# A change to a kernel

A Trainium2 kernel in raw Bass. Each change is traced through the code before it is run; then its result is given, and at the end why.

## The inputs

From the reference program:

~~~python
D_MODEL = 1024
BATCH = 1
SEQ = 256
DEPTH = 2
DEC_BATCH = 8
DEC_SEQ = 1
PAST_LEN = 256
PAGE_SIZE = 128
D_POOL = D_MODEL // 2
POOL_WINDOWS = (2, 4, 8, 16)
POOL_GROUP = D_POOL // len(POOL_WINDOWS)
POOL_HIST = max(POOL_WINDOWS) - 1
D_CONV = D_MODEL // 2
CONV_WIDTH = 3
HEAD_DIM = 64
N_HEADS = D_MODEL // HEAD_DIM
N_KV = 4
GROUP = N_HEADS // N_KV
D_ATTN = N_HEADS * HEAD_DIM
D_KV = N_KV * HEAD_DIM
ROT_DIM = HEAD_DIM // 4
ROPE_THETA = 500000.0
CMP_LEN = 32
CMP_STRIDE = 16
SEL_LEN = 64
N_SEL = 8
WINDOW = 512
Q_BLOCK = 64
FORCE_SCORE = 1.0e4
LN_EPS = 1e-5
ALPHA = (2 * DEPTH) ** 0.25
BETA = (8 * DEPTH) ** -0.25
IN_SIZES = (D_POOL, D_POOL,
            D_CONV, D_CONV, D_CONV, D_CONV,
            D_ATTN, D_KV, D_KV, D_KV, D_KV, D_KV, D_KV, 3 * N_HEADS, D_ATTN,
            3 * D_MODEL)
D_IN = sum(IN_SIZES)
kernel_name = 'nsa_pool_conv_gated_hybrid_step'
~~~

The reference program's inputs, by name, type and shape:

~~~text
x_prompt: float32 [1, 256, 1024]
x_sample: float32 [8, 1, 1024]
cache_k_cmp: float32 [2, 20, 128, 4, 64]
cache_v_cmp: float32 [2, 20, 128, 4, 64]
cache_k_sel: float32 [2, 20, 128, 4, 64]
cache_v_sel: float32 [2, 20, 128, 4, 64]
page_table: int32 [8, 2]
state_k_win: float32 [2, 8, 256, 4, 64]
state_v_win: float32 [2, 8, 256, 4, 64]
state_pool: float32 [2, 8, 15, 512]
state_conv: float32 [2, 8, 2, 512]
w_in: float32 [2, 1024, 9776]
pool_w: float32 [2, 4, 128, 128]
pool_scale: float32 [2, 512]
conv_w: float32 [2, 3, 512]
cmp_pe: float32 [2, 2, 32, 64]
cmp_w: float32 [2, 2, 2048, 64]
proj_a: float32 [2, 512, 1024]
proj_b: float32 [2, 512, 1024]
proj_c: float32 [2, 1024, 1024]
w_out: float32 [2, 1024, 1024]
ln_g: float32 [2, 1024]
ln_b: float32 [2, 1024]
~~~

## The kernel

This version passes the check below. Parts that the changes do not touch are left out, as marked.

~~~python
from contextlib import ExitStack
import numpy as np
import concourse.bass as bass
from concourse import mybir
F32 = mybir.dt.float32
F32R = mybir.dt.float32r
BF16 = mybir.dt.bfloat16
I32 = mybir.dt.int32
ALU = mybir.AluOpType
ACT = mybir.ActivationFunctionType
AX_X = mybir.AxisListType.X
P = 128
DEPTH = 2
D_MODEL = 1024
SEQ = 256
NB = 8
T = SEQ + NB
PAST = 256
KEYS = PAST + 1
HD = 64
HEADS = 16
PAIRS = HEADS // 2
GP = 2
R = 4
CT = 16
TAPS = 32
CMP_CACHED = NB * 2 * 4 * P // 2
CMP_OWN = 2 * 4 * SEQ // 2
NC = 15
KT8 = D_MODEL // P
ALPHA = (2 * DEPTH) ** 0.25
EPS = 1e-5
QK = HD ** -0.5
MASKED = -1.0e30
FLOOR = -1.0e29
WINDOWS = (2, 4, 8, 16)
HIST = 15
KC, VC, KS, KW, VS, VW, Q, NG = 0, 2, 4, 6, 8, 10, 12, 20
PU, CB, CC, CX, PZ, CZ, AZ = 21, 25, 29, 33, 37, 41, 45
KEPT = 53
LATE = 38
Y_A_HI, Y_B_HI, Y_C_HI, M_HI = VS, CZ, KC, AZ
LATE_PV = 46
ROPED = [KS, KS + 1, KW, KW + 1] + list(range(Q, Q + 8))
RING = 5
PRM = {}
_at = 0
for _name, _n in (("pool_scale", 4), ("conv_w", 12), ("ln_g", 8), ("ln_b", 8), ("pe_k", CT), ("pe_v", CT),
                  ("pool_hist", 4 * NB * HIST), ("conv_hist", 4 * 2 * NB), ("pool_w", 4 * P)):
    PRM[_name] = (_at, _n)
    _at += _n
N_PRM = _at
CST = {}
_at = 0
for _name, _n in (("rope_c", T), ("rope_s", T), ("cmp_c", CT), ("cmp_s", CT), ("ident", P), ("perm", P),
                  ("causal", P), ("cmp_mask", 2 * CT), ("own_row", NB), ("own_head", 4 * P),
                  ("inv_count", 4 * CT), ("gate_head", HEADS), ("gate_type", 3),
                  ("own_pick", GP * 2 * HD)):
    CST[_name] = (_at, _n)
    _at += _n
N_CST = _at
ST_PP, ST_PS, ST_CP, ST_CS, N_ST = 0, 60, 540, 548, 612
def make_order():
    order = []
    for n in range(21):
        order.append(("dense", n))
        if n - 1 in ROPED:
            order.append(("rope", n - 1))
        if n in (9, 10):
            order.append(("cmp_swap", n - 9))
        if n == 13:
            order += [("v_rows", 0), ("v_rows", 1)]
        if n == 15:
            order.append(("v_new_in", 0))
        if n == 18:
            order.append(("v_new", 0))
    order += [("cmp_k", 0), ("gates", 0), ("cmp_v", 0), ("cmp_sum", 0), ("cmp_sum", 1), ("dense", 21),
              ("cmp_rope", 0), ("cmp_vrows", 0), ("dense", 22), ("cmp_scores", 0), ("dense", 23), ("cmp_soft", 0),
              ("dense", 24)]
    nxt = 25
    for p in range(PAIRS):
        order.append(("scores", p))
        if p == 0:
            order.append(("cmp_turn", 0))
        for g2 in range(2):
            u = 2 * p + g2
# ... lines 87 to 120 left out
POOL_AFTER = (1, 3, 4, 6, 7, 9, 10, 12)
GATE_RING = 3
Y_PARTS = [(CB, Y_B_HI, 4), (PU, Y_A_HI, 4)] + [(Q + 2 * n, Y_C_HI + 2 * n, 2) for n in range(4)]
ORDER = make_order()
_silu = [s for s in ORDER if s[0] == "silu" or s[0] == "dense" and s[1] >= AZ]
SIGMOIDS, SIGMOIDS_BEFORE = len(_silu), {s: n + 1 for n, s in enumerate(_silu)}
SLOTS_OF_STEP = {"dense": 1, "cmp_k": 1, "cmp_v": 1, "gate": 1, "merge": 2, "out": 1}
SLOT_OF, SLOTS = {}, 0
for _step in ORDER:
    if _step[0] in SLOTS_OF_STEP:
        SLOT_OF[_step] = SLOTS
        SLOTS += SLOTS_OF_STEP[_step[0]]
SLOT_CK, SLOT_CV = SLOT_OF["cmp_k", 0], SLOT_OF["cmp_v", 0]
SPLIT_SLOTS = [n for n in range(SLOTS) if not SLOT_CK <= n < SLOT_CV + 1]
SPLIT_NO = {n: d for d, n in enumerate(SPLIT_SLOTS)}
SPLITS = len(SPLIT_SLOTS)
HI_RING = 3
D0, D1, SA, SB, PT0, PT1, OT, MI = range(8)
def banks_of(step, i):
# ... lines 140 to 149 left out
    if step == "scores":
        return [SA, SB, MI]
    if step == "pv":
        return [OT]
    if step == "mix":
        return [(SA, SB, PT0, PT1)[i]]
    if step == "v_rows":
        return [(PT0, PT1)[i]]
    if step == "cmp_sum":
        return [(PT1, SA)[i]]
    if step == "one_scores":
        return [(SA, PT0)[i]]
    if step == "one_turn":
        return [(PT1, SB)[i]]
    if step == "one_pv":
        return [OT] if i else []
    return {"rope": [MI], "v_new": [SB], "cmp_swap": [MI], "cmp_k": [SA, SB], "gates": [MI],
            "cmp_v": [OT, PT0], "cmp_rope": [MI],
            "cmp_vrows": [SB], "cmp_scores": [SA], "cmp_turn": [PT0], "one_cmp_scores": [SB],
            "one_cmp_turn": [MI], "one_out": [MI]}.get(step, [])
def plan_fills():
    fill, total = {}, [0] * 8
    for step, i in ORDER:
        for j, b in enumerate(banks_of(step, i)):
            total[b] += 1
            fill[step, i, j] = (b, total[b])
    return fill, total
FILL, FILLS = plan_fills()
BY_SLOT = set(SLOTS_OF_STEP)
FILLED = [sum(1 for (s, i, j), (b, k) in FILL.items() if b == bank and s not in BY_SLOT) for bank in range(8)]
def filled_count(step, i, j):
    bank, k = FILL[step, i, j]
    return bank, sum(1 for (s, a, c), (b, m) in FILL.items() if b == bank and m <= k and s not in BY_SLOT)
def plan_splits():
    split = {}
    for step, i in ORDER:
        if step in SLOTS_OF_STEP and step not in ("cmp_k", "cmp_v"):
            used = [SPLIT_NO[SLOT_OF[step, i] + j] for j in range(SLOTS_OF_STEP[step])]
            split[step, i] = [d + 2 for d in used]
    for p in range(PAIRS):
        split["scores", p] = split.pop(("dense", 25 + 2 * p))
    split["out", KT8 - 2], split["out", KT8 - 1], split["norm", 0] = [], [SPLITS], [SPLITS + 1]
    return split
SPLIT_AT = plan_splits()
SLOTS_IN = [sum(1 for i in range(SLOTS) if i % RING == s) for s in range(RING)]
VECTOR_STEPS = 101
def trunk(nc, x_in, weights, params, consts, pages, kcmp, vcmp, ksel, vsel, kwin, vwin,
          y_out, kv_out, state_out, kwin_out, vwin_out):
    n_pool = kcmp.shape[1]
    with ExitStack() as ctx:
        def sb(name, shape, dt=F32):
            return ctx.enter_context(nc.sbuf_tensor(name, shape, dt))
        def sem(name):
            return ctx.enter_context(nc.semaphore(name))
        bank = [ctx.enter_context(nc.psum_tensor(f"bank{b}", [P, 512], F32)) for b in range(8)]
        def shared(name, shape, at, dt=F32R):
            return nc.alloc_sbuf_tensor_at(name, shape, dt, offset=at)
        x_hi = sb("x_hi", [P, KT8, T], F32R)
        x_lo = sb("x_lo", [P, KT8, T], F32R)
# ... lines 209 to 228 left out
        v_rows = sb("v_rows", [P, 2, 4 * P])
        v_new_c = sb("v_new_c", [P, GP, 2, NB])
        v_new = sb("v_new", [2 * NB, GP * P])
# ... lines 232 to 239 left out
        tmp = sb("tmp", [P, 3, 288])
# ... lines 241 to 259 left out
        NE = HIST + SEQ
# ... lines 261 to 267 left out
        zf = z[:, :, :].rearrange("p a t -> p (a t)")
# ... lines 269 to 281 left out
        def c(name):
            at, n = CST[name]
            return cst[:, at:at + n]
        def pr(name, i=0, n=None):
            at, size = PRM[name]
            return prm[:, at + i:at + i + (size if n is None else n)]
        ident, perm = c("ident"), c("perm")
# ... lines 289 to 294 left out
        win_k_landed, win_v_landed = sem("win_k_landed"), sem("win_v_landed")
        slots_done = sem("slots_done")
        x_ready = sem("x_ready")
        x_hi_ready = sem("x_hi_ready")
        w_hi_ready, w_lo_ready = sem("w_hi_ready"), sem("w_lo_ready")
        output_ready = sem("output_ready")
        scaled, residual = sem("scaled"), sem("residual")
        filled = [sem(f"bank{b}_filled") for b in range(8)]
        emptied = [sem(f"bank{b}_emptied") for b in range(8)]
        tables_ready = sem("tables_ready")
        vector_step = sem("vector_step")
        roped = sem("roped")
        cmp_in_ready = sem("cmp_in_ready")
        v_new_ready = sem("v_new_ready")
        gate_d_ready = sem("gate_d_ready")
        cmp_out_ready = sem("cmp_out_ready")
        kc_ready = sem("kc_ready")
        cmp_shifted, cmp_exped, cmp_probs = sem("cmp_shifted"), sem("cmp_exped"), sem("cmp_probs")
        max_ready, probs_ready = sem("max_ready"), sem("probs_ready")
        early_odd = sem("early_odd_scores")
        q_pad_clear, q_pad_ready = sem("q_pad_clear"), sem("q_pad_ready")
        k_new_ready = sem("k_new_ready")
        one_max_ready, one_exped, one_probs = sem("one_max_ready"), sem("one_exped"), sem("one_probs")
        sel_v_used = sem("sel_v_used")
        sigmoids = sem("sigmoids")
# ... lines 320 to 329 left out
        def split_weight(d):
            following, d = divmod(d, SPLITS)
            slot = SPLIT_SLOTS[d]
            return following, d, slot, slot % RING, d % HI_RING
        block = ctx.enter_context(nc.Block())
        def wait_slot(eng, l, step, i, j=None):
            s = SLOT_OF[step, i] + (SLOTS_OF_STEP[step] - 1 if j is None else j)
            eng.wait_ge(slots_done, l * SLOTS + RING + s + 1)
        def wait_filled(eng, l, step, i, j=0):
            b, k = filled_count(step, i, j)
            eng.wait_ge(filled[b], l * FILLED[b] + k)
        def wait_emptied(eng, l, step, i, j=0):
            b, k = FILL[step, i, j]
            eng.wait_ge(emptied[b], l * FILLS[b] + k)
        @block.sync
        def _(sp):
            def load(row, i):
                return sp.dma_start(ring[:, i % RING, :, :], weights[row].rearrange("a p (k n) -> (a p) k n", k=KT8)
                                    ).then_inc(landed[i % RING], 16)
            load(slice(0, 1), 0)
            for k in range(KT8 // 2):
                part = slice(2 * k, 2 * k + 2)
                sp.dma_start(m[:, part, :], x_in[:, part, :]).then_inc(x_loaded[k], 16)
                if k == 1:
                    load(slice(1, 2), 1)
            for l in range(DEPTH):
                for n in range(2, SLOTS + 2):
                    following, i = divmod(n, SLOTS)
                    if l + following == DEPTH:
                        continue
                    before = i - RING if i >= RING else max(j for j in range(SLOTS) if j % RING == i) - SLOTS
                    sp.wait_ge(slots_done, (l + following) * SLOTS + RING + before + 1)
                    load(bass.ds(l * SLOTS + n, 1), i)
                    if n == RING:
                        sp.wait_ge(x_ready, l * (KT8 // 2) + KT8 // 2)
                        sp.dma_start(prm[:, :], params[l]).then_inc(params_loaded, 16)
            for k in range(KT8 // 2):
                part = slice(2 * k, 2 * k + 2)
                sp.wait_ge(output_ready, k + 1)
                sp.dma_start(y_out[:, part, :], m[:, part, :]).then_inc(y_stored, 16)
            sp.wait_ge(y_stored, KT8 // 2 * 16)
        @block.gpsimd
        def _(pool):
            pool.dma_start(page[:, :], pages).then_inc(pages_loaded, 16)
            pool.memset(ones[:, :], 1.0 / D_MODEL)
            pool.memset(eps[:, :], EPS)
            for which in range(2):
                pool.memset((cache_a, cache_b)[which][:, CMP_CACHED + CMP_OWN // 2:CMP_CACHED + CMP_OWN], 0.0)
            for t in (kc_all, vc_all, kc_bd):
                dims = " ".join("abcd"[:len(t.shape) - 1])
                pool.memset(t[tuple(slice(None) for _ in t.shape)].rearrange(f"p {dims} -> p ({dims})"), 0.0)
            pool.memset(p_cmp[:, :], 0.0)
            pool.wait_ge(landed[RING - 1], 16)
            pool.dma_start(cst[:, :], consts).then_inc(consts_loaded, 16)
            pool.wait_ge(consts_loaded, 16)
            pool.tensor_copy(causal_b[:, :], c("causal"))
            pool.tensor_copy(ident_b[:, :], ident).then_inc(tables_ready, 1)
            pool.wait_ge(pages_loaded, 16)
            def load_pages(l, cache, dst_of, landed_sem):
                with pool.Fori(0, NB) as b:
                    for half in range(2):
                        pg = pool.value_load(page[0:1, bass.ds(b * 2 + half, 1)], min_val=0, max_val=n_pool - 1)
                        pool.dma_start(dst_of(b, half), cache[bass.ds(l, 1), bass.ds(pg, 1)].rearrange(
                            "a b p n -> (a b p) n" if len(cache.shape) == 4 else "a b p g n -> (a b p) g n")
                            ).then_inc(landed_sem, 16)
            def cmp_dst(view):
                return lambda b, half: view[:, bass.ds(b * 2 + half, 1), :].rearrange("p s t -> p (s t)")
            def go():
                pool.sem_inc(pool_goes, 1)
            for l in range(DEPTH):
# ... lines 400 to 402 left out
                load_pages(l, vcmp, cmp_dst(cmp_view[1]), cmp_v_landed)
                pool.wait_ge(roped, l * len(ROPED) + 4)
                wait_emptied(pool, l, "dense", VW)
                wait_emptied(pool, l, "dense", VW + 1)
                go()
                pool.dma_start(kv_out[l], h[:, 0:12, :]).then_inc(kv_stored, 16)
                wait_slot(pool, l, "cmp_k", 0)
                go()
                load_pages(l, ksel, lambda b, half: k_one[:, bass.ds(b, 1), :, half * P:half * P + P].rearrange(
# ... lines 412 to 448 left out
        def _(pe):
            pe.sem_inc(slots_done, RING)
            for l in range(DEPTH):
                def weight(i):
                    s = i % RING
                    pe.wait_ge(landed[s], (l * SLOTS_IN[s] + i // RING + 1) * 16)
                    return ring[:, s]
                def split_weight_at(i):
                    d = SPLIT_NO[i]
                    pe.wait_ge(w_lo_ready, l * SPLITS + d + 1)
                    return w_hi[:, d % HI_RING], w_lo[:, i % RING]
                def out_bank(step, i, j=0):
                    b, k = FILL[step, i, j]
                    if k > 1:
                        pe.wait_ge(emptied[b], l * FILLS[b] + k - 1)
                    return bank[b]
                def done(ins, step, i, j=0):
                    b, _ = FILL[step, i, j]
                    ins.then_inc(filled[b], 1)
                def product(out, w, rhs, k0=0, kn=KT8, ready=None):
                    w_high, w_rest = w
                    for k in range(kn):
                        if ready:
                            ready(k)
                        high, rest = rhs(k)
                        pe.matmul(out, w_high[:, k0 + k, :], high, start=(k == 0), stop=False)
                        pe.matmul(out, w_rest[:, k0 + k, :], high, start=False, stop=False)
                        ins = pe.matmul(out, w_high[:, k0 + k, :], rest, start=False, stop=(k == kn - 1))
                    return ins
                def own_scores(out, n, keys):
                    for q in range(2):
                        for gp in range(GP):
                            for b4 in range(4):
                                b = 4 * q + b4
                                ins = pe.matmul(out[32 * b4:32 * b4 + 32, 0:n], q_pad[:, b, gp, :], keys(b, gp),
                                                start=(q == 0 and gp == 0), stop=(q == 1 and gp == 1),
                                                skip_group_check=True)
                    return ins
                def x_tile(k):
                    return x_hi[:, k, :], x_lo[:, k, :]
                for step, i in ORDER:
                    if step == "dense":
# ... lines 491 to 493 left out
                        elif i == 0:
                            outs, ws = [], []
                            for n in range(2):
                                ws.append(split_weight_at(n))
                                outs.append(out_bank(step, n)[:, 0:T])
                                for k in range(KT8):
                                    if n == 0 and k % 2 == 0:
                                        pe.wait_ge(x_hi_ready, l * (KT8 // 2) + k // 2 + 1)
                                    for part in ws[n]:
                                        pe.matmul(outs[n], part[:, k, :], x_hi[:, k, :],
                                                  start=(k == 0 and part is ws[n][0]), stop=False)
                            for n in range(2):
                                for k in range(KT8):
                                    if n == 0 and k % 2 == 0:
                                        pe.wait_ge(x_ready, l * (KT8 // 2) + k // 2 + 1)
                                    ins = pe.matmul(outs[n], ws[n][0][:, k, :], x_lo[:, k, :], start=False,
                                                    stop=(k == KT8 - 1))
                                ins.then_inc(slots_done, 1)
                    elif step == "rope":
                        if i == ROPED[0]:
                            pe.wait_ge(tables_ready, 1)
                        wait_emptied(pe, l, "dense", i)
                        out = out_bank(step, i)
                        done(pe.matmul(out[:, 0:T], perm, h[:, i, :], start=True, stop=True), step, i)
                    elif step == "v_rows":
                        if i == 0:
                            for n in (VW, VW + 1):
                                wait_emptied(pe, l, "dense", n)
                        out = out_bank(step, i)
                        for n in range(4):
                            ins = pe.transpose(out[:, n * P:n * P + P], h[:, VS + n, i * P:i * P + P], ident)
                        done(ins, step, i)
                    elif step == "v_new":
                        out = out_bank(step, i)
                        pe.wait_ge(v_new_ready, l + 1)
                        for gp in range(GP):
                            ins = pe.transpose(out[0:2 * NB, gp * P:gp * P + P],
                                               v_new_c[:, gp, :, :].rearrange("p a b -> p (a b)"), ident)
                        done(ins, step, i)
                    elif step == "gates":
                        wait_emptied(pe, l, "dense", NG)
                        out = out_bank(step, i)
# ... lines 536 to 538 left out
                        ins = pe.matmul(out[:, 2 * P:2 * P + 3], gate_d[0:48, :, :].rearrange("p a b -> p (a b)"),
                                        c("gate_type")[0:48, :], start=True, stop=True)
                        done(ins, step, i)
                    elif step in ("cmp_k", "cmp_v"):
                        which = int(step == "cmp_v")
                        outs = [out_bank(step, i, j) for j in range(2)]
                        pe.wait_ge(cmp_v_landed if which else cmp_k_landed, (l + 1) * 16 * 2 * NB)
                        pe.wait_ge(cmp_in_ready, 2 * l + 1 + which)
                        w = weight(SLOT_OF[step, i])
                        rows = (cache_a, cache_b)[which]
                        for tap in range(KT8):
                            pe.matmul(outs[0][:, 0:CMP_CACHED // KT8], w[:, tap, :], rows[:, tap:CMP_CACHED:KT8],
                                      start=(tap == 0), stop=(tap == KT8 - 1))
                            ins = pe.matmul(outs[1][:, 0:CMP_OWN // KT8], w[:, tap, :],
                                            rows[:, CMP_CACHED + tap:CMP_CACHED + CMP_OWN:KT8],
                                            start=(tap == 0), stop=(tap == KT8 - 1))
                        ins.then_inc(slots_done, 1)
                    elif step == "cmp_swap":
                        src = (KC, VC)[i]
                        for gp in range(GP):
                            wait_emptied(pe, l, "dense", src + gp)
                        out = out_bank(step, i)
                        for gp in range(GP):
                            for j in range(2):
                                ins = pe.matmul(out[j * HD:j * HD + HD, gp * SEQ:(gp + 1) * SEQ],
                                                ident[:, (1 - j) * HD:(2 - j) * HD], h[:, src + gp, 0:SEQ],
                                                start=True, stop=True)
                        done(ins, step, i)
                    elif step == "cmp_sum":
                        out = out_bank(step, i)
                        for j in range(2):
                            wait_emptied(pe, l, "cmp_v" if i else "cmp_k", 0, j)
                        for half in range(2):
                            for g2 in range(2):
                                ins = pe.matmul(out[g2 * HD:g2 * HD + HD, 0:10 * GP * NC].rearrange(
                                    "p (s g c) -> p s g c", g=GP, c=NC), ident[:, half * HD:half * HD + HD],
                                    halves[:, i, :, g2:4:2, half:half + NC], start=(half == 0), stop=(half == 1))
                        done(ins, step, i)
                    elif step == "cmp_rope":
                        out = out_bank(step, i)
                        wait_emptied(pe, l, "cmp_sum", 0)
                        done(pe.matmul(out[:, 0:288], perm, kc_all[:, :, :, :].rearrange("p g s c -> p (g s c)"),
                                       start=True, stop=True), step, i)
                    elif step == "cmp_vrows":
                        out = out_bank(step, i)
# ... lines 584 to 590 left out
                    elif step == "cmp_scores":
                        out = out_bank(step, i)
                        pe.wait_ge(kc_ready, l + 1)
                        pe.wait_ge(roped, (l + 1) * len(ROPED))
                        for qi in range(2):
                            for n in range(8):
# ... lines 597 to 614 left out
                        def late_scores(g2, br):
                            rows = slice(g2 * HD, g2 * HD + HD)
                            pe.matmul(late[g2][:, br * 2 * P:(br + 1) * 2 * P], h[rows, tile, P:2 * P],
                                      h[rows, (KS, KW)[br] + gp, 0:2 * P], start=(br == 0), stop=False,
                                      skip_group_check=True)
                        def early_scores(g2):
                            rows = slice(g2 * HD, g2 * HD + HD)
                            return pe.matmul(early[:, g2 * 2 * P:(g2 + 1) * 2 * P].rearrange("p (a n) -> p a n", a=2),
                                             h[rows, tile, 0:P], h[rows, KS + gp:KW + gp + 1:KW - KS, 0:P],
                                             start=(g2 == 1), stop=False, skip_group_check=True)
                        def masked(bank_, parts, j):
                            done(pe.matmul(parts, ident_b[:, :],
                                           causal_b[:, :].unsqueeze(1).to_broadcast([P, parts.shape[1], P]),
                                           start=False, stop=True, skip_group_check=True), step, i, j)
# ... lines 629 to 647 left out
                    elif step == "pv":
                        gp, r = i // R, i % R
                        if i == 0:
                            wait_emptied(pe, l, "v_rows", 0)
                            wait_emptied(pe, l, "v_rows", 1)
                            wait_emptied(pe, l, "cmp_turn", 0)
                            wait_emptied(pe, l, "cmp_vrows", 0)
# ... lines 655 to 672 left out
                    elif step == "one_scores":
                        out = out_bank(step, i)
                        pe.wait_ge(win_k_landed if i else sel_k_landed, (l + 1) * (16 if i else 16 * 2 * NB))
                        pe.wait_ge(k_new_ready, 2 * l + i + 1)
                        ins = own_scores(out, KEYS, lambda b, gp: k_one[:, b, gp, :])
# ... lines 678 to 691 left out
                    elif step == "one_pv":
                        if i == 0:
                            out_bank("one_pv", 1)
                        wait_emptied(pe, l, "one_turn", i)
                        pe.wait_ge(win_v_landed if i else sel_v_landed, (l + 1) * (16 if i else 16 * 2 * NB))
                        for half in range(2):
                            for b in range(NB):
# ... lines 699 to 735 left out
                    elif step == "merge":
                        w = split_weight_at(SLOT_OF[step, i])
                        if i == 0:
                            pe.wait_ge(y_split, len(Y_PARTS) * l + 2)
                        out = out_bank(step, i, 0)
                        product(out[:, 0:T], w, lambda k: (h_r[:, Y_A_HI + k, :], h_r[:, PU + k, :]), 0, 4)
# ... lines 742 to 745 left out
                        if i == 0:
                            pe.wait_ge(y_split, len(Y_PARTS) * (l + 1))
                        out = out_bank(step, i, 2)
                        product(out[:, 0:T], w, lambda k: (h_r[:, Y_C_HI + k, :], h_r[:, Q + k, :])
                                ).then_inc(slots_done, 1)
                    elif step == "out":
                        def merge_tile(k):
                            return h_r[:, M_HI + k, :], m_lo[:, k, :]
# ... lines 754 to 787 left out
        def _(act):
            def round_weight(slot, d):
                act.activation(w_hi[:, d % HI_RING], ring[:, slot % RING], ACT.Copy).then_inc(w_hi_ready, 1)
# ... lines 791 to 797 left out
            for l in range(DEPTH):
                def emptied_by(ins, step, i, j=0):
                    ins.then_inc(emptied[FILL[step, i, j][0]], 1)
                def round_next(step, i, which=None):
                    for n, d in enumerate(SPLIT_AT.get((step, i), [])):
# ... lines 803 to 805 left out
                        if l + following == DEPTH:
                            continue
                        act.wait_ge(landed[s], ((l + following) * SLOTS_IN[s] + slot // RING + 1) * 16)
                        if d >= HI_RING:
                            act.wait_ge(slots_done, (l + following) * SLOTS + RING + SPLIT_SLOTS[d - HI_RING] + 1)
                        else:
                            last = max(e for e in range(SPLITS) if e % HI_RING == d)
                            act.wait_ge(slots_done, (l + following - 1) * SLOTS + RING + SPLIT_SLOTS[last] + 1)
                        round_weight(slot, d)
                for step, i in ORDER:
# ... lines 816 to 878 left out
                    elif step == "one_cmp_scores":
                        act.wait_ge(one_max_ready, 3 * l + 1)
                        act.activation(p_cmp[:, 0:NC], bank[SB][:, 0:NC], ACT.Exp, bias=one_max[:, 2:3],
                                       accum_out=one_sum[:, 2:3]).then_inc(emptied[SB], 1)
                    elif step == "one_scores":
                        act.wait_ge(one_max_ready, 3 * l + 2 + i)
# ... lines 885 to 899 left out
                    elif step == "y_high":
                        src, dst, tiles = Y_PARTS[i]
                        act.wait_ge(y_ready, len(Y_PARTS) * l + i + 1)
                        if i == 1:
                            act.wait_ge(kv_stored, (l + 1) * 16)
# ... lines 905 to 916 left out
                    elif step == "norm":
# ... lines 918 to 922 left out
                        act.wait_ge(squared_sum, l + 1)
                        act.activation(rstd[:, :], bank[SB][:, 0:T], ACT.Sqrt, bias=eps[:, :]).then_inc(std_ready, 1)
                        for n in range(KT8):
                            if n % 2 == 0:
# ... lines 927 to 929 left out
                            if n % 2:
                                ins.then_inc(output_ready if l == DEPTH - 1 else x_hi_ready, 1)
        @block.vector
        def _(dve):
            def rest_of_weight(slot, d):
                dve.tensor_tensor(w_lo[:, slot % RING], ring[:, slot % RING], w_hi[:, d % HI_RING].bitcast(F32),
                                  ALU.subtract).then_inc(w_lo_ready, 1)
            def rest_of_input(k):
                dve.tensor_tensor(x_lo[:, 2 * k:2 * k + 2, :], m[:, 2 * k:2 * k + 2, :],
                                  x_hi[:, 2 * k:2 * k + 2, :].bitcast(F32), ALU.subtract).then_inc(x_ready, 1)
# ... lines 940 to 945 left out
            for l in range(DEPTH):
                steps = [0]
                def link(ins):
                    steps[0] += 1
                    ins.then_inc(vector_step, 1)
                    dve.wait_ge(vector_step, l * VECTOR_STEPS + steps[0])
                def emptied_by(ins, step, i, j=0):
                    ins.then_inc(emptied[FILL[step, i, j][0]], 1)
                    wait_emptied(dve, l, step, i, j)
                def rotate(src, psum, cos, sin, scratch):
                    dve.tensor_tensor(scratch, psum, sin, ALU.mult)
                    return dve.tensor_tensor(src, src, cos, ALU.mult)
                def rest_next(step, i, which=None):
                    for n, d in enumerate(SPLIT_AT.get((step, i), [])):
                        if which is not None and n != which:
                            continue
                        following, d, slot, _, _ = split_weight(d)
                        if l + following == DEPTH:
                            continue
                        dve.wait_ge(w_hi_ready, (l + following) * SPLITS + d + 1)
                        rest_of_weight(slot, d)
                for step, i in ORDER:
# ... lines 968 to 973 left out
                    if step == "cmp_k":
                        dve.wait_ge(x_hi_ready, (l + 1) * (KT8 // 2))
                        dve.memset(zf[:, 0:NB * GP * 32], 0.0).then_inc(q_pad_clear, 1)
                        dve.wait_ge(q_pad_clear, l + 1)
                        dve.wait_ge(roped, (l + 1) * len(ROPED))
                        for g2 in range(2):
                            rows = slice(g2 * HD, g2 * HD + HD)
                            for gp in range(GP):
                                for q in range(2):
                                    at = q * 16 + gp * 8 + g2
                                    ins = dve.tensor_copy(
                                        q_pad[rows, 4 * q:4 * q + 4, gp, at:at + 7:2],
                                        h[rows, Q + gp * R:Q + gp * R + R, SEQ + 4 * q:SEQ + 4 * q + 4
                                          ].rearrange("p r b -> p b r"))
                        ins.then_inc(q_pad_ready, 1)
                        dve.wait_ge(q_pad_ready, l + 1)
                        wait_emptied(dve, l, "dense", NG)
                        for q in range(2):
                            ins = dve.tensor_tensor(
                                gate_d[0:48, q:NB:2, :],
                                h[0:48, NG, SEQ + 4 * q:SEQ + 4 * q + 4].unsqueeze(2).to_broadcast([48, 4, HEADS]),
                                c("gate_head")[0:48, :].unsqueeze(1).to_broadcast([48, 4, HEADS]), ALU.mult)
                        ins.then_inc(gate_d_ready, 1)
                        dve.wait_ge(gate_d_ready, l + 1)
                    if step == "rope":
                        wait_filled(dve, l, step, i)
                        emptied_by(dve.tensor_tensor(tmp[:, 0, 0:T], bank[MI][:, 0:T], c("rope_s"), ALU.mult), step, i)
                        link(dve.tensor_tensor(h[:, i, :], h[:, i, :], c("rope_c"), ALU.mult))
                        wait_emptied(dve, l, step, i)
                        dve.tensor_tensor(h[:, i, :], h[:, i, :], tmp[:, 0, 0:T], ALU.add).then_inc(roped, 1)
                        dve.wait_ge(roped, l * len(ROPED) + ROPED.index(i) + 1)
                    elif step == "v_new_in":
                        for n in (VW, VW + 1):
                            wait_emptied(dve, l, "dense", n)
                        dve.tensor_copy(v_new_c[:, :, :, :], h[:, VS:VS + 4, SEQ:T].rearrange(
                            "p (a g) b -> p g a b", a=2)).then_inc(v_new_ready, 1)
                        dve.wait_ge(v_new_ready, l + 1)
                    elif step == "v_new":
                        wait_filled(dve, l, step, i)
                        emptied_by(dve.tensor_copy(v_new[:, :], bank[SB][0:2 * NB, 0:2 * P]), step, i)
                    elif step == "gates":
                        wait_filled(dve, l, step, i)
                        link(dve.tensor_copy(gate[:, 0:96].rearrange("p (q n) -> p q n", q=2),
                                             bank[MI][:, 0:2 * P].rearrange("p (q n) -> p q n", q=2)[:, :, 0:48]))
                        emptied_by(dve.tensor_copy(gate[:, 96:99], bank[MI][:, 2 * P:2 * P + 3]), step, i)
                    elif step == "cmp_swap":
                        if i == 0:
                            dve.wait_ge(params_loaded, (l + 1) * 16)
                        own = (cache_a, cache_b)[i][:, CMP_CACHED:CMP_CACHED + CMP_OWN].rearrange(
                            "p (u g c s) -> p u g c s", u=2, g=4, c=CT)
                        wait_filled(dve, l, step, i)
                        for gp in range(GP):
                            for j in range(2):
                                rows = slice(j * HD, j * HD + HD)
                                dve.tensor_copy(own[rows, 0, 2 * gp + j, :, :],
                                                h[rows, (KC, VC)[i] + gp, 0:SEQ].rearrange(
                                                    "p (c j s) -> p j c s", c=CT, j=2)[:, j])
                                ins = dve.tensor_copy(own[rows, 0, 2 * gp + 1 - j, :, :],
                                                      bank[MI][rows, gp * SEQ:(gp + 1) * SEQ].rearrange(
                                                          "p (c j s) -> p j c s", c=CT, j=2)[:, j])
                        emptied_by(ins, step, i)
                        dve.tensor_copy(own[:, 1, :, 0:2, :], pr(("pe_k", "pe_v")[i]).rearrange(
                            "p (c s) -> p c s", c=2).unsqueeze(1).to_broadcast([P, 4, 2, KT8])
                            ).then_inc(cmp_in_ready, 1)
                        dve.wait_ge(cmp_in_ready, 2 * l + 1 + i)
                    elif step == "cmp_sum":
                        which = i
                        b = FILL[step, i, 0][0]
                        wait_filled(dve, l, step, i)
                        link(dve.tensor_copy(bias[:, which:which + 1], bank[b][:, 18 * NC:18 * NC + 1]))
                        out = (vc_all if which else kc_all)[:, :, :, 0:NC].rearrange("p g s c -> p s g c")
                        src = bank[b][:, 0:18 * NC].rearrange("p (s g c) -> p s g c", g=GP, c=NC)
                        for gp in range(GP):
                            ins = dve.tensor_scalar(out[:, :, gp, :], src[:, :, gp, :], bias[:, which:which + 1], None,
                                                    ALU.add)
                            if gp == 0:
                                link(ins)
# ... lines 1051 to 1095 left out
                    elif step == "cmp_soft":
# ... lines 1097 to 1099 left out
                        link(dve.reciprocal(c_sum[:, :], c_sum[:, :]))
                        wait_emptied(dve, l, "gates", 0)
                        link(dve.tensor_tensor(c_sum[:, :].rearrange("p (q n) -> p q n", q=2),
                                               c_sum[:, :].rearrange("p (q n) -> p q n", q=2),
# ... lines 1104 to 1107 left out
                    elif step == "scores":
# ... lines 1109 to 1112 left out
                        dve.tensor_reduce(u_max[:, :, 2:4], bank[MI][:, :].rearrange("p (g a n) -> p g a n", g=2, a=2),
                                          AX_X, ALU.max, negate=True).then_inc(max_ready, 1)
                        wait_filled(dve, l, step, i, 1)
                        dve.tensor_reduce(u_max[:, 1, 0:2], bank[SB][:, :].rearrange("p (a n) -> p a n", a=2),
                                          AX_X, ALU.max, negate=True).then_inc(max_ready, 1)
                        dve.wait_ge(max_ready, l * HEADS + 2 * i + 2)
                    elif step == "exp":
                        if i % 2 == 0:
                            rest_next("scores", i // 2)
                    elif step == "scale":
                        if i == HEADS // 2:
                            wait_slot(dve, l, "cmp_k", 0)
                            dve.tensor_copy(k_one[:, :, :, PAST], h[:, KS:KS + 2, SEQ:T].rearrange("p g b -> p b g")
                                            ).then_inc(k_new_ready, 1)
# ... lines 1127 to 1267 left out
                    elif step == "y":
# ... lines 1269 to 1274 left out
                        ins.then_inc(y_ready, 1)
                        dve.wait_ge(y_ready, len(Y_PARTS) * l + i + 1)
                    elif step == "y_rest":
                        lo, hi, tiles = Y_PARTS[i]
                        dve.wait_ge(y_hi_ready, len(Y_PARTS) * l + i + 1)
                        dve.tensor_tensor(h_r[:, lo:lo + tiles, :], h[:, lo:lo + tiles, :],
                                          h_r[:, hi:hi + tiles, :].bitcast(F32), ALU.subtract).then_inc(y_split, 1)
                    elif step == "merge":
                        rest_next(step, i, 0)
# ... lines 1284 to 1298 left out
                        wait_emptied(dve, l, step, i, 2)
                        dve.tensor_tensor(m[:, i, :], m[:, i, :], tmp[:, 1, 0:T], ALU.add).then_inc(merged, 1)
                        dve.wait_ge(merged, l * KT8 + i + 1)
                        dve.wait_ge(m_hi_ready, l * KT8 + i + 1)
                        dve.tensor_tensor(m_lo[:, i, :], m[:, i, :], h_r[:, M_HI + i, :].bitcast(F32), ALU.subtract
                                          ).then_inc(m_split, 1)
                    elif step == "out":
                        dve.tensor_tensor(z[:, i, :], x_hi[:, i, :].bitcast(F32), x_lo[:, i, :].bitcast(F32),
                                          ALU.add).then_inc(residual, 1)
                        dve.wait_ge(residual, l * KT8 + i + 1)
                        wait_slot(dve, l, step, i)
# ... lines 1310 to 1350 left out
    for cos, sin, at in (("rope_c", "rope_s", pos), ("cmp_c", "cmp_s", cpos)):
# ... lines 1352 to 1369 left out
        rows = q + (1 - qi) * P
# ... lines 1371 to 1379 left out
    for gp in range(GP):
# ... lines 1381 to 1386 left out
def kernel(**inputs):
# ... lines 1388 to 1390 left out
    D = DEPTH
    def tiles(w):
        _, kk, n = w.shape
        return w.reshape(D, kk // P, P, n // P, P).transpose(0, 3, 2, 1, 4).reshape(D, n // P, P, kk // P * P)
    sizes = (512, 512, 512, 512, 512, 512, 1024, 256, 256, 256, 256, 256, 256, 48, 1024, 3072)
    at = dict(zip(("pu", "pz", "cb", "cc", "cx", "cz", "q", "kc", "vc", "ks", "vs", "kw", "vw", "ng", "az", "mg"),
                  np.concatenate([[0], np.cumsum(sizes)[:-1]])))
# ... lines 1398 to 1400 left out
    def part(name, n):
        return w_in[:, :, at[name]:at[name] + n]
    ng = np.zeros((D, D_MODEL, P), np.float32)
    ng[:, :, 0:48] = w_in[:, :, at["ng"] + (head[None, :] * 3 + np.arange(3)[:, None]).reshape(-1)]
    first = tiles(np.concatenate([part("kc", 256), part("vc", 256), part("ks", 256), part("kw", 256),
                                  part("vs", 256), part("vw", 256), w_in[:, :, at["q"] + by_head], ng], axis=2))
# ... lines 1407 to 1414 left out
    dense = np.concatenate([first, second], axis=1)
    rows = {"dense": lambda i: [dense[:, i]], "cmp_k": lambda i: [cmp[:, 0]],
            "cmp_v": lambda i: [cmp[:, 1]], "gate": lambda i: [mg[:, i % 3, i // 3]],
            "merge": lambda i: [ab[:, i], pc[:, i]], "out": lambda i: [out_w[:, i]]}
    weights = np.stack([row for step, i in ORDER if step in rows for row in rows[step](i)], axis=1)
    weights = weights.reshape(D * SLOTS, P, KT8 * P)
    def by_part(v, n):
        return v.reshape(D, n, P).transpose(0, 2, 1)
# ... lines 1423 to 1432 left out
    def cache_cols(v):
        return v.reshape(D, pool_n, P, GP, P).transpose(0, 1, 4, 3, 2)
    def cache_chunks(v):
        return v.reshape(D, pool_n, KT8, 2, KT8, 4, HD).transpose(0, 1, 3, 6, 5, 2, 4).reshape(D, pool_n, P, 4 * HD)
# ... lines 1437 to 1448 left out
    for name in arrays:
        arrays[name] = np.ascontiguousarray(arrays[name])
        args.append(nc.dram_tensor(name + "_dram", arrays[name].shape, mybir.dt.from_np(arrays[name].dtype),
                                   kind="ExternalInput").ap())
    for name, shape in outs.items():
        args.append(nc.dram_tensor(name + "_dram", shape, F32, kind="ExternalOutput").ap())
# ... lines 1455 to 1461 left out
    def p_of(v):
        return v[:, 0:SEQ].reshape(D, 1, SEQ, 4, HD)
    def s_of(v):
        return v[:, SEQ:T].reshape(D, NB, 1, 4, HD)
# ... lines 1466 to 1478 left out
~~~

## The check

Each version is built for the chip and then run in the instruction-level simulator with its race detector on. The run must end, and the outputs must be finite and agree with the reference within bounds. A version can fail by a data race, a semaphore race, a deadlock, NaN or inf, wrong values, a read of memory that it has not written, or a refusal by the build. The simulator fills memory that was never written with NaN and refuses most reads of bytes that still belong to an earlier tile. The race detector takes semaphore waits and drains, with what follows from them, as order. Queue order serves between TensorE's matmuls and transposes, except in the row-tile case below; on another engine it does not order a compute instruction's write after an earlier compute instruction's read, whatever the distance. It also counts as data races, when nothing orders them, two engines on one PSUM bank and 32-partition quadrant, reads included; two matmuls from different row tiles of one tiling mode into one bank and quadrant; and two Pool instructions in which different Q7 cores both read or both write the same 16 partitions, the cores being counted from each operand's start partition. A wait on an engine's compute instruction covers its earlier compute instructions. Most reads of SBUF or PSUM bytes last written under another tensor's name are refused, padding included.

## Change 1, to the kernel above

~~~diff
--- before.py
+++ after.py
@@ -42,6 +42,8 @@
 Y_A_HI, Y_B_HI, Y_C_HI, M_HI = VS, CZ, KC, AZ
 LATE_PV = 46
 ROPED = [KS, KS + 1, KW, KW + 1] + list(range(Q, Q + 8))
+ROPE_PAIRS = [KS, KW] + list(range(Q, Q + 8, 2))
+ROPE_AFTER = [8, 10, 16, 17, 19, 20]
 RING = 5
 PRM = {}
 _at = 0
@@ -64,8 +66,8 @@
     order = []
     for n in range(21):
         order.append(("dense", n))
-        if n - 1 in ROPED:
-            order.append(("rope", n - 1))
+        if n in ROPE_AFTER:
+            order.append(("rope", ROPE_AFTER.index(n)))
         if n in (9, 10):
             order.append(("cmp_swap", n - 9))
         if n == 13:
@@ -163,7 +165,7 @@
         return [(PT1, SB)[i]]
     if step == "one_pv":
         return [OT] if i else []
-    return {"rope": [MI], "v_new": [SB], "cmp_swap": [MI], "cmp_k": [SA, SB], "gates": [MI],
+    return {"v_new": [SB], "cmp_k": [SA, SB], "gates": [MI],
             "cmp_v": [OT, PT0], "cmp_rope": [MI],
             "cmp_vrows": [SB], "cmp_scores": [SA], "cmp_turn": [PT0], "one_cmp_scores": [SB],
             "one_cmp_turn": [MI], "one_out": [MI]}.get(step, [])
@@ -191,8 +193,10 @@
     split["out", KT8 - 2], split["out", KT8 - 1], split["norm", 0] = [], [SPLITS], [SPLITS + 1]
     return split
 SPLIT_AT = plan_splits()
+SWAP_AFTER = {SLOT_OF["dense", n + 1]: n for n in [KC, VC] + ROPE_PAIRS}
+ROPE_Z = [0, 2, 0, 2, 4, 6]
 SLOTS_IN = [sum(1 for i in range(SLOTS) if i % RING == s) for s in range(RING)]
-VECTOR_STEPS = 101
+VECTOR_STEPS = 95
 def trunk(nc, x_in, weights, params, consts, pages, kcmp, vcmp, ksel, vsel, kwin, vwin,
           y_out, kv_out, state_out, kwin_out, vwin_out):
     n_pool = kcmp.shape[1]
@@ -304,6 +308,8 @@
         tables_ready = sem("tables_ready")
         vector_step = sem("vector_step")
         roped = sem("roped")
+        z_clear = sem("z_clear")
+        halves_landed = [sem("rope_halves_landed"), sem("cmp_halves_landed")]
         cmp_in_ready = sem("cmp_in_ready")
         v_new_ready = sem("v_new_ready")
         gate_d_ready = sem("gate_d_ready")
@@ -346,6 +352,29 @@
             def load(row, i):
                 return sp.dma_start(ring[:, i % RING, :, :], weights[row].rearrange("a p (k n) -> (a p) k n", k=KT8)
                                     ).then_inc(landed[i % RING], 16)
+            def swap(l, first):
+                for n in (first, first + 1):
+                    wait_emptied(sp, l, "dense", n)
+                if first in ROPE_PAIRS:
+                    u = ROPE_PAIRS.index(first)
+                    if u == 0:
+                        sp.wait_ge(z_clear, 1)
+                    if 2 <= u < 4:
+                        sp.wait_ge(roped, l * len(ROPED) + 2 * (u - 1))
+                    if u >= 4:
+                        sp.wait_ge(cmp_in_ready, 2 * l + u - 3)
+                    dst = ROPE_Z[u]
+                    for at in (0, 8, HD, HD + 8):
+                        to = at + 8 if at % HD == 0 else at - 8
+                        sp.dma_start(z[to:to + 8, dst:dst + 2, :], h[at:at + 8, first:first + 2, :]
+                                     ).then_inc(halves_landed[0], 16)
+                else:
+                    if first == KC:
+                        sp.wait_ge(z_clear, 1)
+                    dst = 4 if first == KC else 6
+                    for at in (0, HD):
+                        sp.dma_start(z[HD - at:2 * HD - at, dst:dst + 2, 0:SEQ], h[at:at + HD, first:first + 2, 0:SEQ]
+                                     ).then_inc(halves_landed[1], 16)
             load(slice(0, 1), 0)
             for k in range(KT8 // 2):
                 part = slice(2 * k, 2 * k + 2)
@@ -360,6 +389,8 @@
                     before = i - RING if i >= RING else max(j for j in range(SLOTS) if j % RING == i) - SLOTS
                     sp.wait_ge(slots_done, (l + following) * SLOTS + RING + before + 1)
                     load(bass.ds(l * SLOTS + n, 1), i)
+                    if before in SWAP_AFTER and not following:
+                        swap(l, SWAP_AFTER[before])
                     if n == RING:
                         sp.wait_ge(x_ready, l * (KT8 // 2) + KT8 // 2)
                         sp.dma_start(prm[:, :], params[l]).then_inc(params_loaded, 16)
@@ -372,6 +403,7 @@
         def _(pool):
             pool.dma_start(page[:, :], pages).then_inc(pages_loaded, 16)
             pool.memset(ones[:, :], 1.0 / D_MODEL)
+            pool.memset(zf, 0.0).then_inc(z_clear, 1)
             pool.memset(eps[:, :], EPS)
             for which in range(2):
                 pool.memset((cache_a, cache_b)[which][:, CMP_CACHED + CMP_OWN // 2:CMP_CACHED + CMP_OWN], 0.0)
@@ -509,13 +541,9 @@
                                     ins = pe.matmul(outs[n], ws[n][0][:, k, :], x_lo[:, k, :], start=False,
                                                     stop=(k == KT8 - 1))
                                 ins.then_inc(slots_done, 1)
-                    elif step == "rope":
-                        if i == ROPED[0]:
+                    elif step == "v_rows":
+                        if l == 0 and i == 0:
                             pe.wait_ge(tables_ready, 1)
-                        wait_emptied(pe, l, "dense", i)
-                        out = out_bank(step, i)
-                        done(pe.matmul(out[:, 0:T], perm, h[:, i, :], start=True, stop=True), step, i)
-                    elif step == "v_rows":
                         if i == 0:
                             for n in (VW, VW + 1):
                                 wait_emptied(pe, l, "dense", n)
@@ -553,17 +581,6 @@
                                             rows[:, CMP_CACHED + tap:CMP_CACHED + CMP_OWN:KT8],
                                             start=(tap == 0), stop=(tap == KT8 - 1))
                         ins.then_inc(slots_done, 1)
-                    elif step == "cmp_swap":
-                        src = (KC, VC)[i]
-                        for gp in range(GP):
-                            wait_emptied(pe, l, "dense", src + gp)
-                        out = out_bank(step, i)
-                        for gp in range(GP):
-                            for j in range(2):
-                                ins = pe.matmul(out[j * HD:j * HD + HD, gp * SEQ:(gp + 1) * SEQ],
-                                                ident[:, (1 - j) * HD:(2 - j) * HD], h[:, src + gp, 0:SEQ],
-                                                start=True, stop=True)
-                        done(ins, step, i)
                     elif step == "cmp_sum":
                         out = out_bank(step, i)
                         for j in range(2):
@@ -996,12 +1013,16 @@
                         ins.then_inc(gate_d_ready, 1)
                         dve.wait_ge(gate_d_ready, l + 1)
                     if step == "rope":
-                        wait_filled(dve, l, step, i)
-                        emptied_by(dve.tensor_tensor(tmp[:, 0, 0:T], bank[MI][:, 0:T], c("rope_s"), ALU.mult), step, i)
-                        link(dve.tensor_tensor(h[:, i, :], h[:, i, :], c("rope_c"), ALU.mult))
-                        wait_emptied(dve, l, step, i)
-                        dve.tensor_tensor(h[:, i, :], h[:, i, :], tmp[:, 0, 0:T], ALU.add).then_inc(roped, 1)
-                        dve.wait_ge(roped, l * len(ROPED) + ROPED.index(i) + 1)
+                        first, at = ROPE_PAIRS[i], ROPE_Z[i]
+                        if l == 0 and i == 0:
+                            dve.wait_ge(tables_ready, 1)
+                        dve.wait_ge(halves_landed[0], (l * len(ROPE_PAIRS) + i + 1) * 4 * 16)
+                        tiles, swapped = h[:, first:first + 2, :], z[:, at:at + 2, :]
+                        dve.tensor_tensor(swapped, swapped, c("rope_s").unsqueeze(1).to_broadcast([P, 2, T]), ALU.mult)
+                        link(dve.tensor_tensor(tiles, tiles, c("rope_c").unsqueeze(1).to_broadcast([P, 2, T]),
+                                               ALU.mult))
+                        dve.tensor_tensor(tiles, tiles, swapped, ALU.add).then_inc(roped, 2)
+                        dve.wait_ge(roped, l * len(ROPED) + 2 * i + 2)
                     elif step == "v_new_in":
                         for n in (VW, VW + 1):
                             wait_emptied(dve, l, "dense", n)
@@ -1021,17 +1042,16 @@
                             dve.wait_ge(params_loaded, (l + 1) * 16)
                         own = (cache_a, cache_b)[i][:, CMP_CACHED:CMP_CACHED + CMP_OWN].rearrange(
                             "p (u g c s) -> p u g c s", u=2, g=4, c=CT)
-                        wait_filled(dve, l, step, i)
+                        dve.wait_ge(halves_landed[1], (2 * l + i + 1) * 2 * 16)
                         for gp in range(GP):
                             for j in range(2):
                                 rows = slice(j * HD, j * HD + HD)
                                 dve.tensor_copy(own[rows, 0, 2 * gp + j, :, :],
                                                 h[rows, (KC, VC)[i] + gp, 0:SEQ].rearrange(
                                                     "p (c j s) -> p j c s", c=CT, j=2)[:, j])
-                                ins = dve.tensor_copy(own[rows, 0, 2 * gp + 1 - j, :, :],
-                                                      bank[MI][rows, gp * SEQ:(gp + 1) * SEQ].rearrange(
+                                dve.tensor_copy(own[rows, 0, 2 * gp + 1 - j, :, :],
+                                                      z[rows, 4 + 2 * i + gp, 0:SEQ].rearrange(
                                                           "p (c j s) -> p j c s", c=CT, j=2)[:, j])
-                        emptied_by(ins, step, i)
                         dve.tensor_copy(own[:, 1, :, 0:2, :], pr(("pe_k", "pe_v")[i]).rearrange(
                             "p (c s) -> p c s", c=2).unsqueeze(1).to_broadcast([P, 4, 2, KT8])
                             ).then_inc(cmp_in_ready, 1)
~~~

### Trace

1. The diff, in order.
- `ROPE_PAIRS = [4, 6, 12, 14, 16, 18]` and `ROPE_AFTER = [8, 10, 16, 17, 19, 20]`: six rope steps of two tiles replace twelve.
- `make_order` emits ("rope", 0..5).
- `banks_of` drops MI for rope and cmp_swap.
- `SWAP_AFTER` maps a slot to a first tile; `ROPE_Z` picks z tiles; `VECTOR_STEPS` goes 101 to 95.
- New semaphores: `z_clear` and two `halves_landed`.
- SP gains `swap`: DMAs from h to z, called inside the load loop.
- Pool gains `memset(zf, 0.0)`.
- PE loses rope and cmp_swap; the `tables_ready` wait moves to v_rows.
- DVE's rope and cmp_swap read z in place of bank MI and wait on `halves_landed`.

2. Bank counts. `FILL`, `FILLS` and `FILLED` are computed from ORDER and `banks_of`, so removing MI fills shifts every MI count consistently. PE's `done`, DVE's `wait_filled` and `emptied_by` go away together for both steps. `banks_of` is partly left out, but the printed dictionary loses the two entries whose PE code is also gone. These counts close.

3. `VECTOR_STEPS`. The old rope had one `link` in each of 12 steps; the new one has one in each of 6. cmp_swap had none before or after. 101 - 12 + 6 = 95. Closed.

4. `roped`. Each new rope does `.then_inc(roped, 2)`, so six of them give 12 = `len(ROPED)` per layer. Rope 0 waits for 2, rope 5 for 12. Pool's `l * len(ROPED) + 4` now means ropes 0 and 1, that is tiles 4 to 7, the four K tiles as before. Closed.

5. When SP issues. KC = 0 maps to the slot of dense 1, VC = 2 to dense 3, KS = 4 to dense 5, KW = 6 to dense 7, and Q = 12, 14, 16, 18 to dense 13, 15, 17, 19. At n = 5, `before` is 0 and params load. At n = 6, `before` is 1 and `swap(l, 0)` runs. For i < RING `before` is negative, hence not a key. So every swap is called once per layer, in the order KC, VC, KS, KW, Q...

6. Can SP block for ever? u = 2 (after dense 13) waits `roped` 2, which rope 0, placed after dense 8, gives. u = 3 waits 4, from rope 1 after dense 10. u = 4 waits `cmp_in_ready` 1, from cmp_swap 0 after dense 9; u = 5 waits 2, from cmp_swap 1 after dense 10. Each producer needs only earlier swaps, and params are issued earlier at n = 5. The ring load for that n precedes the swap. No cycle shows.

7. z contents. The rope DMAs write rows 0..15 and 64..79; DVE multiplies all 128 rows. Who wrote the rest? Pool's `memset(zf, 0.0).then_inc(z_clear, 1)` covers all eight tiles under z, and SP waits `z_clear` before the KC and KS swaps. Its queue issues every later swap after that wait, and DVE follows through the DMA semaphores. In layer 1 the rows hold finite values too. The value of `rope_s` on the unrotated rows, and any sign carried by `perm`, sit in unprinted constants, so that part cannot be settled here.

8. Reuse of z. u = 2 writes tiles 0, 1 again after `roped` 2, which the add that reads `swapped` increments; u = 3 the same with 4. Tiles 4, 5 and 6, 7 pass from cmp_swap to u = 4, 5 behind `cmp_in_ready`, attached to a DVE instruction after the z reads. DVE's q_pad `memset` of zf comes after all ropes, whose `roped` waits it passed. These reuses close.

9. DMA legality. Each destination such as `z[to:to + 8, dst:dst + 2, :]` takes its partitions from dim 0; the later dims stay in the row. Sources are alike, SBUF to SBUF. The rows pair up: 0 to 8, 8 to 0, 64 to 72, 72 to 64. For cmp_swap, `z[HD - at:2 * HD - at]` exchanges the two halves. On DVE, h and z both start at partition 0, and the cmp copies use the same `rows` on both sides. Closed.

10. h before and after the DMA. SP waits `emptied` for both dense tiles before reading h. DVE writes h in rope only after its `halves_landed` wait, which is meant to stand for the full transfer. Whether it does depends on the count.

11. The rope count. Question: which increments can satisfy DVE's `halves_landed[0]` wait? Rope 0 in layer 0 waits (0 + 0 + 1) * 4 * 16 = 64. Swap u = 0 issues four DMAs, 64 increments in total. Swap u = 1 issues four more on the same semaphore, into z tiles 2, 3.

Is u = 1 held until rope 0 has passed its wait? For u = 1 the code tests `u == 0`, `2 <= u < 4` and `u >= 4`, and none applies. What remains is `slots_done` for dense 7 and `wait_emptied` for dense 6 and 7. Rope 0 stands after dense 8 in ORDER, so none of those implies that DVE has reached it, whichever engine empties the bank.

So up to eight DMAs, 128 increments, may be in flight against a wait for 64. Three complete DMAs of u = 0 plus one of u = 1 also meet it, as do partial mixes.

12. Does SP's queue order rescue this? The Trainium skill's DMA page says that completion is not FIFO per issuing engine. It also says that two DMAs in flight on one semaphore can let a wait pass before the first has landed, because the later DMA's early engine completions fill the count. Each 8-partition DMA may use only a few engines, with the sequencer posting the remaining increments at once, which makes such filling easy. The wait for 64 therefore does not identify its DMAs.

13. The compressed pair. cmp_swap 0 waits `(2 * l + i + 1) * 2 * 16` = 32 on `halves_landed[1]`. KC's two DMAs go out after dense 1, VC's two after dense 3; `swap` gives VC no wait on `cmp_in_ready`. DVE reaches cmp_swap 0 only after dense 9. Hence four DMAs, 64 increments, have been issued by then against a wait for 32, so the count alone does not name its two DMAs. cmp_swap 1 waits for the whole 64, which is sound.

14. The remaining rope waits. u = 2 goes out only after `roped` 2, so rope 0's wait is already past. Rope 1 waits for 128, yet u = 2 may go out before rope 1, since `roped` 2 frees it after rope 0: another mixed count. u = 3 waits for rope 1. u = 4 waits only for cmp_swap 0, u = 5 for cmp_swap 1, and neither follows rope 2 or rope 3 at its wait. The pattern repeats, while the existing loads use one `landed` semaphore per ring slot.

15. Weighing. Counts, reuse and progress close. The fault is the shared semaphore with intermediate waits: the increments of u = 0 and u = 1 are unordered with each other and with the DVE wait on every schedule. A data race on z and h follows from it, but the ambiguous wait comes first, at rope 0 in layer 0. The forecast is a semaphore race; the unprinted rotation constants remain a lesser risk of wrong values.

Verdict before the run: it fails with a semaphore race (chance of passing: 10 in 100).

### Result

The version failed with a semaphore race.

~~~text
SemaphoreRace: DVE (I-9181) waits for semaphore $146 rope_halves_landed >= 64, which can be met by SP (I-93) (incremented it to 16), SP (I-94) (incremented it to 32), SP (I-95) (incremented it to 48), SP (I-96) (incremented it to 64) and also by SP (I-103) (incremented it to 80), SP (I-104) (incremented it to 96), SP (I-105) (incremented it to 112), SP (I-106) (incremented it to 128): on hardware the wait may pass after either.
~~~

## Trying a fix

Step 11 found this fault: `rope_halves_landed >= 64` is rope 0's wait in layer 0, SP I-93 to I-96 are the DMAs of u = 0, and I-103 to I-106 those of u = 1. Step 13's `cmp_halves_landed` is shared in the same way and gets a wait too.

~~~diff
--- before.py
+++ after.py
@@ -365,4 +365,5 @@
                         sp.wait_ge(cmp_in_ready, 2 * l + u - 3)
                     dst = ROPE_Z[u]
+                    sp.wait_ge(halves_landed[0], (l * len(ROPE_PAIRS) + u) * 4 * 16)
                     for at in (0, 8, HD, HD + 8):
                         to = at + 8 if at % HD == 0 else at - 8
@@ -373,4 +374,5 @@
                         sp.wait_ge(z_clear, 1)
                     dst = 4 if first == KC else 6
+                    sp.wait_ge(halves_landed[1], (2 * l + (dst - 4) // 2) * 2 * 16)
                     for at in (0, HD):
                         sp.dma_start(z[HD - at:2 * HD - at, dst:dst + 2, 0:SEQ], h[at:at + HD, first:first + 2, 0:SEQ]
~~~

Each swap now starts after every earlier swap on its semaphore has landed, so later increments follow those that a DVE wait counts. The new waits, at most 704 and 96, need only DMAs already issued, so they add no cycle. The last totals stay 768 and 128. What remains is the unprinted sign and zero rows of `rope_s`, or a data race that the first fault hid; passing is likelier than not. Chance of passing: 77 in 100.

The patched version passed the check.

The run confirms that the two added SP waits suffice in the simulator; the patched version was not run on a chip. The `cmp_halves_landed` hunk was not tested alone, so the run does not show a need for it. The patch cures the fault. It gives up overlap between swaps on one semaphore, and SP's later ring loads wait behind them. No other printed place needs mending.

## Why change 1 failed

The deciding rule is the Trainium skill's DMA page: two DMAs in flight on one semaphore let a wait pass before the first has landed. On hardware `swapped` and `tiles` could then be touched with part or all of the transfer outstanding. The original kernel had no such DMA: rope and cmp_swap went through bank MI with `filled` waits.

The trace in hindsight. The forecast made before the first run was right, by the reported cause: steps 11 and 12 decided it.

Step 14 is likely false where it says "u = 2 may go out before rope 1". `SPLIT_AT` puts weight 13's remainder at dense 11, which follows rope 1 in DVE's order, and PE's dense 13 would wait for it through `w_lo_ready`; the `rest_next` call for dense steps and PE's code for the dense steps after the first two are left out. By the same route step 14's "neither follows rope 2 or rope 3" is likely false for u = 5 and rope 2: weight 19's remainder is placed at dense 17, after rope 2, and u = 5 waits for dense 19. The wider pattern does recur, for instance u = 3 (after dense 15) before rope 2 (after dense 16).

No run reported a fault in step 13's K and V on one semaphore; the patched version orders V's DMAs after K's have landed. The pass settles step 7's doubt about `rope_s` within the check.

To carry over. When groups of DMAs share one completion semaphore, check for each intermediate wait that the next group's DMAs cannot be issued before that wait has passed or the counted group has landed; otherwise the count does not say whose data landed.
